# A change to a kernel

A Trainium2 kernel in Tile. Each change is traced through the code before it is run; then its result is given, and at the end why.

## The inputs

From the reference program:

~~~python
D_MODEL = 1024
BATCH = 1
SEQ = 256
DEPTH = 2
DEC_BATCH = 1
DEC_SEQ = 1024
PAST_LEN = 256
GRID_W = 64
N_EVEN = (DEPTH + 1) // 2
N_ODD = DEPTH // 2
EPS = 1e-6
ROPE_BASE = 10000.0
NEG_INF = -1e30
Q_BLOCK = 128
A_HEADS = 16
A_KV_HEADS = 4
A_HEAD_DIM = 64
A_WIDTH = A_HEADS * A_HEAD_DIM
A_KV_WIDTH = A_KV_HEADS * A_HEAD_DIM
WINDOW = 128
BLOCK = 128
B_HEADS = 4
B_HEAD_DIM = 256
B_WIDTH = B_HEADS * B_HEAD_DIM
B_CHUNK = 64
B_CONV = 3
C_HEADS = 16
C_NOPE = 64
C_ROPE = 32
C_VDIM = 64
C_Q_RANK = 384
C_KV_RANK = 256
C_WIDTH = C_HEADS * C_VDIM
AB_SIZES = [A_WIDTH, A_KV_WIDTH, A_KV_WIDTH, A_WIDTH, B_WIDTH, B_WIDTH, B_WIDTH, B_WIDTH, B_WIDTH, 4 * B_HEADS]
AB_IN = sum(AB_SIZES)
AB_SPLITS = [sum(AB_SIZES[:i + 1]) for i in range(len(AB_SIZES) - 1)]
C_SIZES = [C_Q_RANK, C_KV_RANK, C_ROPE, C_WIDTH]
C_IN = sum(C_SIZES)
C_SPLITS = [sum(C_SIZES[:i + 1]) for i in range(len(C_SIZES) - 1)]
kernel_name = "hybrid_dit_swa_mlstm_mla_step"
F32 = jnp.float32
~~~

The reference program's inputs, by name, type and shape:

~~~text
x_prompt: float32 [1, 256, 1024]
x_sample: float32 [1, 1024, 1024]
cache_a_k: float32 [1, 1, 256, 4, 64]
cache_a_v: float32 [1, 1, 256, 4, 64]
state_b_mem: float32 [1, 1, 2, 4, 256, 256]
state_b_norm: float32 [1, 1, 2, 4, 256]
state_b_max: float32 [1, 1, 2, 4]
cache_c_kv: float32 [1, 1, 256, 256]
cache_c_krope: float32 [1, 1, 256, 32]
c: float32 [1, 1024]
c_ctx: float32 [1024]
norm_g: float32 [2, 1024]
w_mod: float32 [2, 1024, 3072]
b_mod: float32 [2, 3072]
w_in_ab: float32 [1, 1024, 7696]
sink_a: float32 [1, 16]
conv_b: float32 [1, 3, 2048]
gate_bias_b: float32 [1, 16]
norm_b: float32 [1, 1024]
w_out_ab: float32 [1, 2048, 1024]
w_in_c: float32 [1, 1024, 1696]
q_norm_c: float32 [1, 384]
w_qb_c: float32 [1, 384, 1536]
kv_norm_c: float32 [1, 256]
w_kvb_c: float32 [1, 256, 2048]
w_out_c: float32 [1, 1024, 1024]
final_norm: float32 [1024]
~~~

## The kernel

This version passes the check below. Parts that the changes do not touch are left out, as marked.

~~~python
import itertools
import re
from contextlib import ExitStack
from functools import partial
import numpy as np
import concourse.bass as bass
import concourse.tile as tile
from concourse import mybir
F32 = mybir.dt.float32
F32R = mybir.dt.float32r
BF16 = mybir.dt.bfloat16
AF = mybir.ActivationFunctionType
# ... lines 13 to 22 left out
KD = D // 128
# ... lines 24 to 82 left out
class Kern:
# ... lines 84 to 105 left out
    def t(self, pool, shape, dt, tag, bufs=None):
        return pool.tile(shape, dt, tag=tag, name=self.nm(tag), **({"bufs": bufs} if bufs else {}))
    def set_psum(self, **banks):
# ... lines 109 to 112 left out
        for p in reversed(list(self.psum)):
            self.psum[p] = self.psum.pop(p)
# ... lines 115 to 124 left out
    def dma(self, out, in_):
        f = lambda a: a.bitcast(F32) if a.dtype == F32R else a
        self.nc.sync.dma_start(f(out), f(in_))
# ... lines 128 to 130 left out
    K = Kern(tc, I, O, dbg)
    with ExitStack() as ctx:
        K.const = ctx.enter_context(tc.tile_pool(name="const", bufs=1))
        K.dram = ctx.enter_context(tc.tile_pool(name="dram", bufs=1, space=DRAM))
        K.left = lambda n: tc.alloc_tile_pool(name=n, bufs=1, side="left", reuse_waits="tile")
        K.right = lambda n: tc.alloc_tile_pool(name=n, bufs=1, side="right", reuse_waits="tile")
        K.set_psum(S=6, T=2)
# ... lines 138 to 141 left out
def pipelined(gens, ahead):
    waiting = []
    for g in gens:
        for use in g:
            waiting.append(use)
            if len(waiting) > ahead:
                waiting.pop(0)()
            yield
    for use in waiting:
        use()
class Flow:
# ... lines 153 to 156 left out
    def step(self):
        for f in self.due.pop(self.now, ()):
            f()
    def drain(self):
        while self.due:
# ... lines 162 to 165 left out
    K.ident = c.tile([128, 128], F32, tag="ident", name="ident")
    K.small = c.tile([128, 5, 128], F32, tag="small", name="small")
# ... lines 168 to 170 left out
    K.vpad = unit[:, 1:5].rearrange("p (a e) -> p a e", a=2)
    K.sel = [unit[:, 1:3], unit[:, 0:2]]
    K.mhalf = c.tile([128, 1], F32, tag="mhalf", name="mhalf")
    nc.vector.memset(K.mhalf, -0.5)
class Startup:
    def __init__(self, K, sp, first, after):
        c = K.const
        self.K, self.sp, self.first, self.after = K, sp, first, after
        self.units = first.fn(first.w)
        first.w[:], after.w[:] = [None] * KD, [None] * KD
        K.condT = c.tile([128, 16], F32, tag="condT", name="condT")
        K.gcol = c.tile([128, 16], F32, tag="gcol", name="gcol")
        K.cw = c.tile([128, 3, 16], F32, tag="cw", name="cw")
        K.modd = [K.t(K.dram, [2, 3 * D], F32, f"modd{l}") for l in range(2)]
        ab = c.tile([128, 2, 2, 8], F32, tag="AB0", name="AB0")
        self.ab = ab.rearrange("p i c k -> p i k c")
        K.Bm, K.A = [ab[:, 0], None], [ab[:, 1], None]
# ... lines 188 to 193 left out
    def run(self, order, room):
        K, nc = self.K, self.K.nc
        self.G = room
        self.by = dict(a=nc.scalar, v=nc.vector, p=nc.gpsimd)
        K.flow = self
# ... lines 199 to 201 left out
        while self.kept or self.last:
            if not self.kept:
                self.kept, self.last = self.last, []
            self.kept.pop(0)()
        K.flow = None
# ... lines 207 to 218 left out
        K = self.K
        K.nc.vector.scalar_tensor_tensor(K.condT, self.th, 1.0, self.cols[:, 0:16], ALU.add, ALU.mult)
        K.condP = cond_cols(K, self.sp)
# ... lines 222 to 237 left out
    def ask(self, b, a):
        b.ask()
        self.wf[b, a] = b.wf.pop(0)
# ... lines 241 to 247 left out
        self.K.nc.scalar.activation(jk, self.x[t], AF.Square, accum_out=ss)
# ... lines 249 to 298 left out
    def C(self, q):
# ... lines 300 to 322 left out
    def t(self, ci, k, by):
        K, t, cd = self.K, self.xT[ci][:, k, :], 0 if ci < 2 else 1
        self.scaled(by, t, t, K.A[0][:, cd, k:k + 1], K.Bm[0][:, cd, k:k + 1])
# ... lines 326 to 342 left out
    def v(self, ci, j):
        u = self.units[3 * j + ci]
        u.done(u.ps)
        taken, before = self.kept.pop(), len(self.kept)
# ... lines 347 to 350 left out
def mod_steps(K, p, blocks, ahead, width=512):
# ... lines 352 to 354 left out
    def ask():
        if parts:
            l, f, k = parts.pop(0)
            w = K.t(p, [128, width], F32, "mw", ahead)
# ... lines 359 to 368 left out
    for _ in range(ahead):
        ask()
    late = None
    for l, f in blocks:
        acc = K.t(p, [128, 2, width], F32, "macc", 2)
        for k in range(KD):
            w = asked.pop(0)
# ... lines 376 to 382 left out
            if late and k == 5:
                late()
                late = None
            yield
        late = partial(total, l, f, acc)
    if late:
        late()
# ... lines 390 to 401 left out
        K.A[1], K.Bm[1] = [K.const.tile([128, 2, 8], F32, tag=f"{n}1", name=f"{n}1") for n in "AB"]
# ... lines 403 to 446 left out
class DenseBlock:
    def __init__(self, K, wp, cols, fn, bufs, width, src="w_in_ab"):
        self.K, self.wp, self.cols, self.fn, self.bufs, self.width = K, wp, cols, fn, bufs, width
# ... lines 450 to 452 left out
        K, F, a = self.K, sum(n for _, n in self.cols), 2 * self.asked
# ... lines 454 to 460 left out
    def split(self):
        K, F, wf = self.K, sum(n for _, n in self.cols), self.wf.pop(0)
# ... lines 463 to 467 left out
    def load(self):
        while len(self.w) < KD:
# ... lines 470 to 492 left out
        self.K, self.w, self.fs, self.F, self.h, self.l, self.done, self.across = K, w, fs, F, h, l, done, across
# ... lines 494 to 497 left out
        K = self.K
# ... lines 499 to 509 left out
        K = self.K
# ... lines 511 to 533 left out
        K = self.K
# ... lines 535 to 545 left out
def weave(main, n, side, total, lag=0):
    spent = 0
    for i in range(n):
        next(main, None)
        while spent * n < (i + 1 - lag) * total:
            spent += next(side, total)
    for _ in side:
        pass
class Dense:
# ... lines 555 to 559 left out
    def stream(self, n, step=0):
        for _ in range(n):
            b = self.blocks.pop(0)
# ... lines 563 to 565 left out
            for cost in b.run():
                self.t += cost if step else 0
                while step and self.t >= step:
                    next(self.mods, None)
                    self.t -= step
                yield cost
    def units(self, n):
        for _ in range(n):
            b = self.cur = self.blocks.pop(0)
# ... lines 575 to 582 left out
    def pump(self, now):
# ... lines 584 to 592 left out
        if b.wf and len(b.w) < 2 * b.bufs - KD and now >= b.when[0]:
            b.when.pop(0)
# ... lines 595 to 597 left out
def gate_row(K, p, l, cd, tag="gate"):
# ... lines 599 to 608 left out
def hT_chunk(K, l, ci, xs_tiles, tmp_pool):
# ... lines 610 to 612 left out
    A, B = K.A[l], K.Bm[l]
# ... lines 614 to 628 left out
def norm_x(K, pool, x, bufs=5):
# ... lines 630 to 644 left out
def rope(K, pool, ps, P, tok0, N, tab, rot, eng=None):
# ... lines 646 to 653 left out
def split_out(K, pool, src, P, N, scale, dh, dl, eng=None):
# ... lines 655 to 680 left out
def split_to(K, pool, src, P, N, scale, dh, dl, l=None, eng=None):
# ... lines 682 to 702 left out
def silu2_out(K, pool, ps, N, dst, tag="sz_th"):
# ... lines 704 to 708 left out
def layer_ab(K):
# ... lines 710 to 717 left out
    d["aT"] = [dram([KD, 128, 128], F32, f"aT{t}") for t in range(NT)]
# ... lines 719 to 724 left out
    K.hTh, K.hTl = [], []
    for ci, (t0, N) in enumerate(CHUNKS):
        K.hTh.append(hp.tile([128, KD, N], F32R, tag=f"hh{ci}", name=f"hTh{ci}"))
        K.hTl.append(hp.tile([128, KD, N], F32R, tag=f"hl{ci}", name=f"hTl{ci}"))
# ... lines 729 to 737 left out
    start = Startup(K, sp, blocks.pop(0), blocks[0])
# ... lines 739 to 743 left out
        K.cvp = right("conv")
    gp = tp = None
    K.set_psum(T=3, S=5)
    with K.tc.manual_schedule():
        start.run(STARTUP, room)
    K.set_psum(S=6, T=2)
# ... lines 750 to 757 left out
    K.tp = gtp = left("gtmp")
# ... lines 759 to 765 left out
    K.tp = tp
    K.y1 = [K.t(K.dram, [128, D], F32, f"y1_{t}") for t in range(NT)]
    K.y2 = [K.t(K.dram, [128, D], F32, f"y2_{t}") for t in range(NT)]
# ... lines 769 to 771 left out
    K.wat = {}
    def release():
        for pool in (stage, tp, wp):
            pool.release()
        K.ring = None
# ... lines 777 to 788 left out
        K.early = [partial(ask, 2)]
        late = [14, 15, 0, 1]
        return place_wout(K, hp, w, wt, p, late, 4, [(k, half) for half in range(2) for k in late])
    def outputs():
        return out_steps(K, at, Attention.ORDER, wt, lambda tt: gate[0 if tt < 8 else 1], lambda tt: x_src(K, tt),
                          lambda tt: ((d["bT"][tt], 0, 5), (d["bT"][tt], 5, 8, d["aT"][tt], 0, 2)), lambda tt: K.y1[tt], first)
    K.set_psum(S=3, mm=3, T=2)
    bp = left("mls")
    K.flow = Flow()
    with K.tc.manual_schedule():
        K.pairs = True
        beside_memory(K, bp, dense, 23, 230)
        K.pairs, K.spread = False, True
        bp.release()
        gp.release()
        K.set_psum(D=2, mm=3, V=1)
# ... lines 805 to 809 left out
        begin, steps = outputs()
        beside_attention(K, ap, dense, place_wout(K, hp, w, wt, stage, [8, 9, 10, 11, 12, 13], 3, bufs=2), first, steps,
                         release)
    K.flow = None
    ap.release()
    K.set_psum(S=5, T=3)
    p = left("wo2")
    wt, splits = load_wout(K, p, w, range(2, 8), early)
    for _ in steps:
        if splits:
            splits.pop(0)()
    assert not splits
    while opened:
        opened.pop().release()
    K.lat = right("hT1")
    hp = K.hp1 = right("hT2")
    K.hTh, K.hTl = [], []
    for ci, (t0, N) in enumerate(CHUNKS):
        hp = K.hp1 if ci else K.lat
        K.hTh.append(hp.tile([128, KD, N], F32R, tag=f"hh{ci}", name=f"h1Th{ci}"))
        K.hTl.append(hp.tile([128, KD, N], F32R, tag=f"hl{ci}", name=f"h1Tl{ci}"))
    wp = K.w1 = right("w1")
    sp = right("cst")
    K.cblocks = c_blocks(K)
    K.cblocks[0].load()
    xst = []
    for tt in range(NT):
        if tt in (0, 8):
            gate = gate_row(K, p, 0, tt // 8)
        y = out_tile(K, p, [(d["aT"][tt], 2, 5), (d["aT"][tt], 5, 8)], wt, gate, K.y1[tt], 3)
# ... lines 840 to 849 left out
        self.K, self.src = K, src
# ... lines 851 to 859 left out
def place_wout(K, p, src, wt, stage, ks, lag, order=None, bufs=4):
# ... lines 861 to 877 left out
def load_wout(K, p, src, ks, early):
    nc = K.nc
    K.wbufs = 2 * len(ks) + 1
# ... lines 881 to 885 left out
    def split(i):
        wf = wfs.pop(0)
# ... lines 888 to 892 left out
def out_tile(K, p, srcs, wt, gate, res, nk, each=None, xb=1, fast=False):
# ... lines 894 to 968 left out
        t0, N = CHUNKS[ci]
# ... lines 970 to 978 left out
    K.sink = ap.tile([128, 16], F32, tag="sink", name="sink")
    K.dma(K.sink, K.I["sink_a"].to_broadcast([128, 16]))
    K.mask = ap.tile([128, 768], F32, tag="mask", name="mask")
# ... lines 982 to 986 left out
        split_to(K, K.tp, ps, 128, N, None, dh, dl, l=K.sc(K.tp, [128, 512], F32R, "so_l"))
    def q_done(ci, j, ps):
        t0, N = CHUNKS[ci]
# ... lines 990 to 992 left out
        t0, N = CHUNKS[ci]
# ... lines 994 to 998 left out
class Attention:
    ORDER = (0, 1, 2, 8, 3, 4, 5, 9, 6, 7)
    LEAD = 12
    def __init__(self, K, ap):
        self.K, self.ap = K, ap
# ... lines 1004 to 1007 left out
        self.use, self.score, self.ask = {}, {}, {}
        for G in self.G:
            G.t0, G.t1 = t, t + len(G.kbs) - 1
            for i in range(len(G.kbs)):
                self.use[t + i] = G, i
# ... lines 1013 to 1041 left out
    def run(self, pump, extra):
        K, flow = self.K, self.K.flow
        for i in range(self.end + 5):
# ... lines 1045 to 1055 left out
            if i in self.use:
                G, k = self.use[i]
                G.turn(k)
                G.split(k)
            if i - 1 in self.use:
                G, k = self.use[i - 1]
# ... lines 1062 to 1070 left out
            def first():
                if i - 1 in self.use:
                    G, k = self.use[i - 1]
# ... lines 1074 to 1082 left out
class Group:
# ... lines 1084 to 1097 left out
        K, d, g, b = self.A.K, self.A.K.d, self.g, self.b
# ... lines 1099 to 1101 left out
    def load_gate(self):
        K, d, g, b = self.A.K, self.A.K.d, self.g, self.b
        self.sz = K.t(self.A.ap, [128, 2, 128], F32, "att_z", 2)
        K.dma(self.sz, d["sza"][g][:, b * 128:(b + 1) * 128].rearrange("(j p) t -> p j t", p=128))
    def scores(self, h):
        K, (kh, kl), b, off, c0 = self.A.K, self.A.kk, self.b, self.off, self.c0
# ... lines 1108 to 1115 left out
        K, ap, S = self.A.K, self.A.ap, self.D[h]
# ... lines 1117 to 1133 left out
        self.A.K.nc.scalar.activation(pv, pv, AF.Exp, bias=nm[:, i], scale=-1.0, accum_out=den[:, i])
# ... lines 1135 to 1142 left out
        K, o = self.A.K, k * 128
# ... lines 1144 to 1147 left out
        K, ap = self.A.K, self.A.ap
# ... lines 1149 to 1153 left out
        K, kb = self.A.K, self.kbs[k]
# ... lines 1155 to 1159 left out
    def out(self):
        K, nc, sz = self.A.K, self.A.K.nc, self.sz
# ... lines 1162 to 1167 left out
        def gated():
            nc.gpsimd.tensor_mul(o, o, sz)
            K.later(lambda: K.dma(K.d["aT"][self.b][2 * self.g:2 * self.g + 2].rearrange("j p t -> p j t"), o))
        K.later(gated)
def beside_attention(K, ap, dense, place, first, steps, release):
    A = Attention(K, ap)
# ... lines 1174 to 1178 left out
    def extra(i):
        nonlocal spent, left, place
        before = spent, left
        while spent < 20 and spent < max(3, (i + 1) * 10 / lead if i < lead else 10 + (i + 1 - lead) / 4):
            spent += next(units, 20)
# ... lines 1184 to 1187 left out
        if i in asks:
            next(place)
# ... lines 1190 to 1193 left out
        while i in begun or i > n + 8 and left > 10 + 145 * (A.end - i) / (A.end - n - 8):
            next(steps)
# ... lines 1196 to 1201 left out
def out_steps(K, at, tts, wt, gate, res, srcs, dst, first, nk=5):
# ... lines 1203 to 1263 left out
    K.nb = pp.tile([128, 8], F32, tag="nb", name="nb")
    nc.vector.tensor_scalar(K.nb, nb[:, 0:8], 0.5, None, ALU.mult)
    K.n0 = pp.tile([128, 2, 4, 2, 2], F32, tag="n0", name="n0")
    K.n1 = pp.tile([128, 2, 4, 2], F32, tag="n1", name="n1")
# ... lines 1268 to 1373 left out
    K.w0 = pp.tile([128, 2, 4, NT], F32, tag="w0b", name="w0b")
# ... lines 1375 to 1379 left out
    K.cols = []
# ... lines 1381 to 1413 left out
        t0, N = CHUNKS[ci]
# ... lines 1415 to 1458 left out
class Visit:
# ... lines 1460 to 1465 left out
    def __init__(self, K, bp, h, st, kept, c, dr, sample, first, last, other, turn=False):
        self.K, self.bp, self.h, self.st, self.kept = K, bp, h, st, kept
# ... lines 1468 to 1474 left out
        K, d, h, c, dr = self.K, self.K.d, self.h, self.c, self.dr
# ... lines 1476 to 1498 left out
    def load_state(self):
        K, I, h, dr = self.K, self.K.I, self.h, self.dr
        if self.first and self.sample:
            C = self.st[self.key] = K.t(self.bp, [128, 2, 258], F32, "Cs", 2)
            K.dma(C[:, :, 0:256], I["state_b_mem"][0, 0, dr, h].rearrange("(j p) e -> p j e", p=128))
            K.nc.vector.tensor_copy(C[:, :, 256:258], K.n0[:, dr, h])
# ... lines 1505 to 1512 left out
    def load_silu(self):
        if not self.other:
            self.sz = self.K.t(self.bp, [128, 256], F32, "sz", 3)
            self.K.dma(self.sz, self.part(768))
    def masked(self):
        K, nc = self.K, self.K.nc
# ... lines 1519 to 1523 left out
        K, nc = self.K, self.K.nc
# ... lines 1525 to 1540 left out
        K, nc, c, um = self.K, self.K.nc, self.c, self.um
# ... lines 1542 to 1554 left out
    def state_split(self):
        if not self.zero:
            K, C = self.K, self.st[self.key]
            self.Ch, self.Cl = [K.t(self.bp, [128, 2, 258], F32R, n, 2) for n in ("Ch", "Cl")]
            K.nc.scalar.copy(self.Ch, C)
            K.nc.vector.tensor_sub(self.Cl, C, self.Ch.bitcast(F32))
    def split(self):
        K, nc = self.K, self.K.nc
# ... lines 1563 to 1575 left out
        K = self.K
# ... lines 1577 to 1595 left out
    def update(self):
        K, nc, c = self.K, self.K.nc, self.c
        if self.renew:
            if self.zero:
                self.st[self.key] = K.t(self.bp, [128, 2, 258], F32, "Cp", 2)
            C = self.st[self.key]
            for j, o in enumerate(self.dC):
                if self.zero:
                    nc.vector.tensor_copy(C[:, j, :], o)
                else:
                    nc.vector.scalar_tensor_tensor(C[:, j, :], C[:, j, :], K.w0[:, self.dr, self.h, c:c + 1], o,
                                                   ALU.mult, ALU.add)
    def normal(self):
        K, nc, out = self.K, self.K.nc, self.H
# ... lines 1610 to 1638 left out
    def gated(self):
        if not self.other:
            K = self.K
            for j in range(2):
                s = slice(j * 128, (j + 1) * 128)
                K.nc.vector.scalar_tensor_tensor(self.hh[:, s], self.pt[:, s], K.nb[:, 2 * self.h + j:2 * self.h + j + 1],
                                                 self.sz[:, s], ALU.mult, ALU.mult)
# ... lines 1646 to 1654 left out
    def keep_state(self):
        if self.final:
            K, C, dr, h = self.K, self.st[self.key], self.dr, self.h
            K.dma(K.O["new_state_b_mem"][0, 0, dr, h].rearrange("(j p) e -> p j e", p=128), C[:, :, 0:256])
            K.nc.vector.tensor_copy(K.n1[:, dr, h], C[:, :, 256])
# ... lines 1660 to 1676 left out
def beside_memory(K, bp, dense, n, total):
# ... lines 1678 to 1682 left out
    for s in range(slots):
# ... lines 1684 to 1689 left out
        while spent * slots < (s + 1) * total:
            spent += next(units, total)
# ... lines 1692 to 1699 left out
def c_blocks(K):
    d = K.dc = {}
# ... lines 1702 to 1704 left out
    d["sz"] = [dram([128, T], F32, f"csz{j}") for j in range(8)]
    d["aT"] = [dram([KD, 128, 256], F32, f"caT{c}") for c in range(5)]
    def z_block(z, wt):
        def done(ci, j, ps):
            t0, N = CHUNKS[ci]
            silu2_out(K, K.szp, ps, N, d["sz"][2 * z + j][:, t0:t0 + N])
# ... lines 1711 to 1716 left out
def latent(K, b, tt, ps):
# ... lines 1718 to 1733 left out
    for f in K.behind.pop((b, tt), ()):
        f()
def q_latent(K, ci):
    t0, N = CHUNKS[ci]
# ... lines 1738 to 1743 left out
    t0, N = CHUNKS[ci] if ci < 3 else (0, 256)
# ... lines 1745 to 1751 left out
def q_rope(K, wr, q, ci):
    t0, N = CHUNKS[ci]
    ps = K.ps()
    products(K, ps[:, 0:N], [t[:, :, q * 128:(q + 1) * 128] for t in wr], [t[ci] for t in K.cq], 3)
    rope_out(K, ps, 128, t0, N, ci < 2, *[K.dc["qr"][s][q][:, t0:t0 + N] for s in range(2)], low=K.nc.gpsimd if ci and q > 1 else None)
# ... lines 1757 to 1771 left out
def k_rope(K, ci):
# ... lines 1773 to 1777 left out
    rope_out(K, pt, 32, t0, N, ci < 2, *[K.dc["kr"][s][:, o:o + N] for s in range(2)], **({} if ci == 1 else dict(add=K.nc.gpsimd, low=K.nc.gpsimd)))
# ... lines 1779 to 1786 left out
def layer_c(K):
    nc, I, d = K.nc, K.I, K.dc
# ... lines 1789 to 1801 left out
    K.cc = cu.tile([128, 2, 288], F32, tag="cc", name="cc")
    dense = Dense(K.cblocks)
    K.dma(K.rtab, I["k_ropec"].rearrange("p (a t) -> p a t", a=2))
    K.dma(K.cc[:, :, 0:256], I["cache_c_kv"][0, 0].rearrange("(a p) f -> p a f", p=128))
    K.dma(K.cc[:, :, 256:288], I["cache_c_krope"][0, 0].rearrange("(a p) f -> p a f", p=128))
    dense.run(1)
    ncol = K.ncol = cu.tile([128, 5], F32, tag="ncol", name="ncol")
    ps = K.psT()
    K.tr(ps[:, 0:5], qnr)
    nc.vector.tensor_scalar(ncol[:, 0:3], ps[:, 0:3], QSC, None, ALU.mult)
    nc.vector.tensor_copy(ncol[:, 3:5], ps[:, 3:5])
    dense.mods = mod_steps(K, cm, [(1, 2 * D + f) for f in range(0, D, 256)], 4, 256)
    dense.run(3, 0.8)
    for _ in dense.mods:
        pass
    cm.release()
    K.szp.release()
    p = K.cu2 = left("cu2")
    wr = [p.tile([128, 3, 512], F32R, tag=f"wr{s}", name=f"wr{s}") for s in range(2)]
    for k in range(3):
        w = K.t(p, [128, 512], F32, "rp_t", 2)
        K.dma(w.rearrange("p (h c) -> p h c", h=16),
              I["w_qb_c"][0, k * 128:(k + 1) * 128].rearrange("p (h c) -> p h c", c=96)[:, :, 64:96])
        nc.scalar.copy(wr[0][:, k], w)
        nc.gpsimd.tensor_sub(wr[1][:, k], w, wr[0][:, k].bitcast(F32))
    K.cu3 = None
    k_rope(K, 3)
    pre = [K.t(p, [128, 2, 2, 2, 64], F32, "wk", 3) for _ in range(3)]
    for w, o in zip(pre, (0, 0, 256)):
        K.dma(w, I["w_kvb_c"][0, :, o:o + 256].rearrange("(k p) (h a c) -> p k h a c", p=128, h=2, a=2))
    K.u = {}
    ckv = [[], []]
    def keys_latent(ci):
        if not ci:
            for t, nm in zip(ckv, ("hh0", "hl0")):
                whole = K.t(K.lat, [128, KD, 512], F32R, nm)
                t += [whole[:, k:k + 2, :] for k in range(0, KD, 2)]
        kv_latent(K, ci, ckv)
    K.behind = {(0, 5): [partial(q_latent, K, 0)], (0, 9): [partial(q_latent, K, 1)], (1, 1): [partial(q_latent, K, 2)]}
    for n, at in enumerate(((0, 7), (0, 8), (1, 0), (1, 2), (1, 3), (1, 4), (1, 6), (1, 8))):
        K.behind.setdefault(at, []).append(partial(q_rope, K, wr, n % 4, n // 4))
    for f, ci, at in ((k_rope, 0, (1, 5)), (k_rope, 1, (1, 9))):
        K.behind.setdefault(at, []).append(partial(f, K, ci))
    for ci, tt in ((0, 5), (3, 7), (1, 9)):
        K.behind.setdefault((1, tt), []).append(partial(keys_latent, ci))
    dense.run(2)
    K.w1.release()
    K.hp1.release()
    lp = K.lat
    spare = [t.pop().rearrange("p k (i g a d) -> p (k i) g a d", i=2, g=2, a=2) for t in ckv]
    wp = right("cw")
    sets = [right("ckv0"), right("cvr")]
    C = Mla(K, wp, cq, ckv)
    C.weights(0, pre[0])
    C.weights_v(0, pre[1:])
    K.cu3 = left("cu3")
    k_rope(K, 2)
    kv_latent(K, 2, ckv)
    for q in range(4):
        q_rope(K, wr, q, 2)
    C.add_set(sets[0])
    K.cu3.release()
    p.release()
    cu.release()
    ap = C.ap = left("catt")
    C.add_queries(ap)
    C.add_values(ap, sets[1], spare=spare)
    for c in range(3):
        C.keys(0, c)
    for c in range(3):
        if c == 2:
            C.queries(0, 0)
        for i in range(2):
            C.values(0, c, i)
    C.add_set(ap)
    K.set_psum(S=3, T=3, V=1, mm=1)
    for p in range(7):
        C.pair(p, C.fill(p))
    fin = {}
    def weights_out():
# ... lines 1882 to 1888 stand in the diff
                while late:
                    late.pop(0)()
                for pool in (sets[1], sets[0], wp, lp):
                    pool.release()
# ... lines 1893 to 1899 stand in the diff
                K.dma(wf, I["w_out_c"][0, k * 128:(k + 1) * 128, sl])
                if k >= 3 and not half:
                    places.append([K.t(p, [128, D], F32R, "w", K.wbufs) for _ in range(2)])
                def split(wf=wf, hl=[t[:, sl] for t in places[k]]):
                    nc.scalar.copy(hl[0], wf)
                    nc.gpsimd.tensor_sub(hl[1], wf, hl[0].bitcast(F32))
                late.append(split)
            yield
        K.dma(fin["fn"], I["final_norm"].unsqueeze(0).to_broadcast([128, D]))
    steps = weights_out()
    def out(tt):
        p = fin["p"]
        if tt in (0, 8):
            fin["gate"] = gate_row(K, p, 1, tt // 8)
        src = d["aT"][tt // 2][:, :, (tt % 2) * 128:(tt % 2) * 128 + 128]
        dst = K.O["y_sample"][0, tt * 128:(tt + 1) * 128] if tt < 8 else K.O["y_prompt"][0, (tt - 8) * 128:(tt - 7) * 128]
        ss = K.t(p, [128, 4], F32, "fss", 3)
        if not tt:
            K.t(p, [128, 40], F32, "fpad", 1)
        yf = K.t(p, [128, 512], F32, "fyf", 1) if tt == NT - 1 else None
        def square(sl, y, x):
            nc.scalar.activation(x[:, sl], y[:, sl], AF.Square, accum_out=ss[:, sl.start // 256:sl.start // 256 + 1])
            if tt == NT - 1 and sl.start:
                nc.gpsimd.tensor_mul(yf[:, sl.start - 512:sl.stop - 512], y[:, sl], fin["fn"][:, sl])
        y = out_tile(K, p, [(src, 0, 4), (src, 4, 8)], fin["w"], fin["gate"], K.y2[tt], 4, square, fast=tt == NT - 1)
        if not tt:
            K.t(p, [128, 40], F32, "gpad", 1)
        if tt == NT - 1:
            nc.vector.tensor_scalar(ss[:, 2:3], ss[:, 2:3], ss[:, 0:1], D * EPS, ALU.add, ALU.add)
            nc.vector.tensor_scalar(ss[:, 3:4], ss[:, 3:4], ss[:, 2:3], 1.0 / D, ALU.add, ALU.mult)
            r = K.t(p, [128, 1], F32, "fr", 4)
            nc.gpsimd.tensor_tensor(r, ss[:, 3:4], K.mhalf, ALU.pow)
            nc.vector.scalar_tensor_tensor(y[:, 0:512], y[:, 0:512], r[:, 0:1], fin["fn"][:, 0:512], ALU.mult, ALU.mult)
            nc.scalar.mul(yf, yf, r[:, 0:1])
            K.dma(dst[:, 0:512], y[:, 0:512])
            K.dma(dst[:, 512:1024], yf)
            return
        nc.vector.tensor_add(ss[:, 0:1], ss[:, 0:1], ss[:, 2:3])
        r = rstd_of(K, p, ss[:, 0:1], D, EPS, "fr")
        for n in range(0, D, 512):
# ... lines 1940 to 1946 stand in the diff
    for tt in range(4, NT):
        out(tt)
    fin["p"].release()
    ap.release()
    lq.release()
class Mla:
    SLOTS = ((3, 4, 5), (0, 1, 2), (3, 5, 0), (4, 6, 1), (0, 2, 4), (3, 5, 1), (4, 6, 3), (0, 2, 1))
    def __init__(self, K, wp, cq, ckv):
# ... lines 1955 to 1961 stand in the diff
                for par in range(2)]
        for s in range(2):
            K.dma(keys[0][s][64:96, :], kr[s])
            for o in (0, 32):
                K.dma(keys[1][s][o:o + 32, :], kr[s])
        self.KV.append(keys)
    def add_values(self, *pools, spare):
        n = 0
        tiles = []
        for pool, k in zip(pools, (3, 2)):
            tiles += [pool.tile([128, 4, 2, 2, 64], F32R, tag=f"cV{i}", name=f"cV{i}") for i in range(n, n + k)]
            n += k
        tiles[3:3] = spare
        self.V = {(p, c): tiles[i] for p, row in enumerate(self.SLOTS) for c, i in enumerate(row)}
    def add_queries(self, pool):
        K = self.K
        for c, (_, N) in enumerate(CHUNKS):
            t = [[pool.tile([128, N], F32R, tag=f"cQ{c}{par}{s}", name=f"cQ{c}{par}{s}") for s in range(2)]
                 for par in range(2)]
            for s in range(2):
                K.nc.gpsimd.tensor_scalar(t[1][s][0:32, :], K.small.rearrange("p a f -> p (a f)")[0:32, 0:N], 0.0, 1.0, ALU.mult, ALU.mult)
            self.Q.append(t)
    def weights(self, p, wk=None):
        K, wp, nc = self.K, self.wp, self.K.nc
        wq = K.t(wp, [128, 3, 2, 96], F32, "wq", 1)
        K.dma(wq, K.I["w_qb_c"][0, :, p * 192:(p + 1) * 192].rearrange("(k p) (h c) -> p k h c", p=128, h=2))
        if wk is None:
            wk = K.t(wp, [128, 2, 2, 2, 64], F32, "wk", 1)
            K.dma(wk, K.I["w_kvb_c"][0, :, p * 256:(p + 1) * 256].rearrange("(k p) (h a c) -> p k h a c", p=128, h=2, a=2))
        q = [K.t(wp, [128, 3, 2, 64], F32R, f"wq{s}", 1) for s in "hl"]
        nc.scalar.copy(q[0], wq[:, :, :, 0:64])
        nc.gpsimd.tensor_sub(q[1], wq[:, :, :, 0:64], q[0].bitcast(F32))
        kk = [K.t(wp, [128, 2, 2, 64], F32R, f"wk{s}", 1) for s in "hl"]
        nc.scalar.copy(kk[0], wk[:, :, :, 0])
        nc.gpsimd.tensor_sub(kk[1], wk[:, :, :, 0], kk[0].bitcast(F32))
        self.w[p] = [[t.rearrange("p k h c -> p k (h c)") for t in w] for w in (q, kk)]
    def weights_v(self, q, wks=None):
        K, wp, nc = self.K, self.wp, self.K.nc
        vv = [K.t(wp, [128, 2, 4, 64], F32R, f"wv{s}", 1) for s in "hl"]
        for i in range(2):
            if wks:
                wk = wks[i]
            else:
                wk = K.t(wp, [128, 2, 2, 2, 64], F32, "wk", 1)
                o = q * 512 + i * 256
                K.dma(wk, K.I["w_kvb_c"][0, :, o:o + 256].rearrange("(k p) (h a c) -> p k h a c", p=128, h=2, a=2))
            h, l = [t[:, :, 2 * i:2 * i + 2] for t in vv]
            nc.scalar.copy(h, wk[:, :, :, 1])
            nc.gpsimd.tensor_sub(l, wk[:, :, :, 1], h.bitcast(F32))
        self.wv[q] = [t.rearrange("p k h c -> p k (h c)") for t in vv]
    def spread(self, ps, dst, cols):
        for par in range(2):
            r = slice(par * 64, par * 64 + 64)
            split_sb(self.K, ps[r], *[t[r, cols] for t in dst[par]])
    def keys(self, p, c):
        ps = self.K.ps()
        products(self.K, ps, self.w[p][1], [t[c] for t in self.ckv], 2)
        self.spread(ps, self.KV[p % 2], slice(c * 512, (c + 1) * 512))
    def values(self, q, c, i):
        K = self.K
        ps = K.ps()
        for j in range(2):
            s = slice((2 * i + j) * 128, (2 * i + j + 1) * 128)
            products(self.K, ps[:, j * 256:(j + 1) * 256], [t[c][:, :, s] for t in self.ckv], self.wv[q], 2)
        src = ps.rearrange("p (j g h d) -> p j g h d", j=2, g=2, h=2)
        for g in range(2):
            v = self.V[2 * q + g, c][:, 2 * i:2 * i + 2]
            split_sb(K, src[:, :, g], v[:, :, :, 0, :], v[:, :, :, 1, :])
    def queries(self, p, ci):
        K, (t0, N) = self.K, CHUNKS[ci]
        ps = K.ps()
        products(self.K, ps[:, 0:N], self.w[p][0], [t[ci] for t in self.cq], 3)
        self.spread(ps[:, 0:N], self.Q[ci], slice(0, N))
        for par, r in ((0, 64), (1, 32)):
            h = (2 * p + par) % 4 * 32
            for s in range(2):
                K.dma(self.Q[ci][par][s][r:r + 32, :], K.dc["qr"][s][p // 2][h:h + 32, t0:t0 + N])
    def fill(self, p):
        q = (p + 1) // 2
        o = 0 if p else 8
        f = [(o, partial(self.queries, p, 1)), (o + (2 if p else 6), partial(self.queries, p, 2)), (4, partial(self.weights, p + 1))]
        if p % 2:
            f += [(8, partial(self.weights_v, q))]
            f += [(14 + 4 * i, partial(self.values, q, i // 2, i % 2)) for i in range(4)]
        elif p:
            f += [(7 + i, partial(self.values, q, 2, i)) for i in range(2)]
        f += [(12 + 6 * c, partial(self.keys, p + 1, c)) for c in range(3)]
        return sorted(f + [(33, partial(self.queries, p + 1, 0))], key=lambda x: x[0])
    def pair(self, p, fill):
        n = 0
        for _ in self.scores(p):
            self.ahead += 1
            if self.ahead > 6 and self.use_step():
                next(self.use)
            while fill and fill[0][0] <= n:
                fill.pop(0)[1]()
            n += 1
    def finish(self):
# ... lines 2060 to 2068 stand in the diff
        K, nc, ap, keys = self.K, self.K.nc, self.ap, self.KV[p % 2]
        for t0, par in ((t0, par) for t0 in range(0, T, 256) for par in range(2)):
            sample = t0 < TS
            ci = t0 // 512
            rows = slice(0, 128 if par else 96)
            Q, KK = [t[rows] for t in self.Q[ci][par]], [t[rows] for t in keys[par]]
            P = {}
            mx = K.t(ap, [128, 2, 3], F32, "cmx", 3)
            den = K.t(ap, [128, 2, 3], F32, "cden", 3)
            def part(bank, bo, b, k0, n):
                q0 = t0 - CHUNKS[ci][0] + b * 128
                qs = slice(q0, q0 + 128)
                o = bank[:, bo:bo + n]
                K.mm(o, Q[0][:, qs], KK[0][:, k0:k0 + n], True, False)
                K.mm(o, Q[0][:, qs], KK[1][:, k0:k0 + n], False, False)
                K.mm(o, Q[1][:, qs], KK[0][:, k0:k0 + n], False, True)
                return o
            def finish(b):
                st = K.t(ap, [128, 8], F32, "cst", 4)
                nm, wt, dw, rd = st[:, 0:1], st[:, 1:4], st[:, 4:7], st[:, 7:8]
                if sample:
                    nc.vector.tensor_reduce(nm, mx[:, b, :], AX.X, ALU.min)
                    nc.scalar.activation(wt, mx[:, b, :], AF.Exp, bias=nm, scale=-1.0)
                    nc.gpsimd.tensor_mul(dw, den[:, b, :], wt)
                    nc.vector.reduce_sum(rd, dw, axis=AX.X)
                    nc.vector.reciprocal(rd, rd)
                    for c in range(3):
                        pv = P[b, c]
                        nc.gpsimd.tensor_scalar(pv, pv, wt[:, c:c + 1], rd, ALU.mult, ALU.mult)
                else:
                    nc.vector.reciprocal(rd, den[:, b, 0:1])
                    nc.gpsimd.tensor_scalar(P[b, 0], P[b, 0], rd, 1.0, ALU.mult, ALU.mult)
            def both(k0, c):
                S = K.psS()
                t = K.t(ap, [128, 512], F32, "cPc", 4)
                for b in range(2):
                    part(S, b * 256, b, k0, 256)
                nc.vector.tensor_reduce(mx[:, :, c], S.rearrange("p (b k) -> p b k", b=2), AX.X, ALU.max, negate=True)
                for b in range(2):
                    P[b, c] = t[:, b * 256:(b + 1) * 256]
                    nc.scalar.activation(P[b, c], S[:, b * 256:(b + 1) * 256], AF.Exp,
                                         bias=mx[:, b, c:c + 1], accum_out=den[:, b, c:c + 1])
            def one(b, c):
                S = K.psS()
                part(S, 0, b, c * 512, 512)
                nc.vector.tensor_reduce(mx[:, b, c:c + 1], S, AX.X, ALU.max, negate=True)
                P[b, c] = K.t(ap, [128, 512], F32, "cP" + "ab"[c], 4)
                nc.scalar.activation(P[b, c], S, AF.Exp, bias=mx[:, b, c:c + 1],
                                     accum_out=den[:, b, c:c + 1])
            if sample:
                one(0, 0)
                yield
                one(0, 1)
                yield
                both(1024, 2)
                finish(0)
                yield
                one(1, 0)
                yield
                one(1, 1)
                finish(1)
            else:
                both(1280, 0)
                finish(0)
                finish(1)
            self.queue.append((p, par, t0, P))
            yield
    def uses(self):
        K, nc = self.K, self.K.nc
        pending = None
        o = sz = None
        while True:
            if not self.queue:
                yield "empty"
                continue
            p, par, t0, P = self.queue.pop(0)
# ... lines 2145 to 2151 stand in the diff
            for i in range(0, nk, 2):
                T_ = K.psT()
                for k in range(2):
                    for b in range(2):
                        s = slice((i + k) % 4 * 128, ((i + k) % 4 + 1) * 128)
                        K.tr(T_[:, k * 256 + b * 128:k * 256 + (b + 1) * 128], P[b, i // 4][:, s])
                ph = K.t(ap, [128, 512], F32R, "cph", 3)
                pl = K.t(ap, [128, 512], F32R, "cpl", 3)
                nc.scalar.copy(ph, T_)
                nc.vector.tensor_sub(pl, T_, ph.bitcast(F32))
                yield "T"
                if pending:
                    pending()
                def pending(i=i, ph=ph, pl=pl, av=av, p=p, par=par, t0=t0, kb0=kb0, nk=nk, o=o, sz=sz):
                    for k in range(2):
                        sl = slice(k * 256, (k + 1) * 256)
                        v = self.V[p, (kb0 + i) // 4][:, (kb0 + i + k) % 4, par].rearrange("p a d -> p (a d)")
                        K.mm(av[:, 0:256], v, ph[:, sl], i + k == 0, False)
                        K.mm(av[:, 0:256], v, pl[:, sl], False, i + k == nk - 1)
                    if i + 2 < nk:
                        return
                    r, oth = slice(par * 64, par * 64 + 64), slice(64 - par * 64, 128 - par * 64)
                    nc.scalar.mul(o[r], av[oth, 0:256], 0.5)
# ... lines 2175 to 2181 stand in the diff
        "cache_c_krope", "c", "c_ctx", "norm_g", "w_mod", "b_mod", "w_in_ab", "sink_a", "conv_b", "gate_bias_b",
        "norm_b", "w_out_ab", "w_in_c", "q_norm_c", "w_qb_c", "kv_norm_c", "w_kvb_c", "w_out_c", "final_norm"]
_OUTS = [("y_prompt", (1, 256, 1024)), ("y_sample", (1, 1024, 1024)), ("new_cache_a_k", (1, 1, 256, 4, 64)),
         ("new_cache_a_v", (1, 1, 256, 4, 64)), ("new_state_b_mem", (1, 1, 2, 4, 256, 256)),
         ("new_state_b_norm", (1, 1, 2, 4, 256)), ("new_state_b_max", (1, 1, 2, 4)),
         ("new_cache_c_kv", (1, 1, 256, 256)), ("new_cache_c_krope", (1, 1, 256, 32))]
def _layouts(inputs):
    inputs = {n: np.asarray(a) for n, a in inputs.items()}
    cols = [inputs["c"], inputs["c_ctx"], inputs["norm_g"], inputs["b_mod"][0, 0:2 * D], inputs["conv_b"][0],
            inputs["b_mod"][1, 0:2 * D], inputs["norm_b"], inputs["state_b_norm"][0, 0]]
    w = inputs["w_mod"][0, :, 0:2 * D].reshape(KD, 128, 2 * KD, 128)
    return {"k_cols": np.ascontiguousarray(np.concatenate([a.reshape(-1, 128) for a in cols]).T),
            "k_wmod": np.ascontiguousarray(w.transpose(2, 1, 0, 3)).reshape(2 * KD, 128, D)}
def kernel(**inputs):
    import concourse.bacc as _bacc
    from concourse.bass_utils import run_bass_kernel_spmd as _run
    nc = _bacc.Bacc("TRN2", target_bir_lowering=False, num_devices=1)
    arrays, I, O = {}, {}, {}
    feeds = {n: np.ascontiguousarray(inputs[n]) for n in _INS}
    feeds.update(_constants())
    feeds.update(_layouts(inputs))
    for n, a in feeds.items():
        arrays[f"in_{n}"] = a
        I[n] = nc.dram_tensor(f"in_{n}", a.shape, mybir.dt.from_np(a.dtype), kind="ExternalInput").ap()
    for n, shape in _OUTS:
        O[n] = nc.dram_tensor(f"out_{n}", shape, F32, kind="ExternalOutput").ap()
    with tile.TileContext(nc, schedule_with_timeline_sim=True) as tc:
        body(tc, I, O)
    r = _run(nc, [arrays], core_ids=[0])
    return tuple(r.results[0][f"out_{n}"] for n, _ in _OUTS)
~~~

## The check

Each version is built for the chip and then run in the instruction-level simulator with its race detector on. The run must end, and the outputs must be finite and agree with the reference within bounds. A version can fail by a data race, a semaphore race, a deadlock, NaN or inf, wrong values, a read of memory that it has not written, or a refusal by the build. The simulator fills memory that was never written with NaN and refuses most reads of bytes that still belong to an earlier tile. Tile gives a tile its slot at its first write; tiles of one tag take their slots in the order in which the code first writes them, while other ready work may be reordered; a deadlock over slots is found when the kernel is built.

## Change 1, to the kernel above

~~~diff
--- before.py
+++ after.py
@@ -1882,7 +1882,7 @@
         more = [K.t(lq, [128, 3, D], F32R, "cq", 2) for _ in range(2)]
         places, late = [[t[:, k, :] for t in more] for k in range(3)], []
         fin["w"] = places
-        for i in range(2 * KD + 1):
+        for i in range(2 * KD + 3):
             k, half = divmod(i, 2)
             sl = slice(half * 512, half * 512 + 512)
             if i == 6:
@@ -1893,7 +1893,7 @@
                 p = fin["p"] = right("fin")
                 fin["fn"] = p.tile([128, D], F32, tag="fn", name="fn")
                 K.wbufs = 12
-            while len(late) > (0 if i < 6 else KD if i < 12 else 2 * KD - i):
+            while len(late) > (0 if i < 6 else KD - 1 if i < 2 * KD else 3 * (2 * KD + 2 - i)):
                 late.pop(0)()
             if i < 2 * KD:
                 wf = K.t(wp, [128, 512], F32, "wqwk"[2 * half:2 * half + 2], 1) if k < 3 else K.t(p, [128, 512], F32, "w", 12)
@@ -1940,7 +1940,7 @@
             sl = slice(n, n + 512)
             nc.vector.scalar_tensor_tensor(y[:, sl], y[:, sl], r[:, 0:1], fin["fn"][:, sl], ALU.mult, ALU.mult)
             K.dma(dst[:, sl], y[:, sl])
-    C.pair(7, [(0, partial(C.queries, 7, 1)), (2, partial(C.queries, 7, 2)), *[(4 + i, partial(next, steps, None)) for i in range(18)],
+    C.pair(7, [(0, partial(C.queries, 7, 1)), (2, partial(C.queries, 7, 2)), *[(4 + i, partial(next, steps, None)) for i in range(20)],
                (24, partial(out, 0)), (29, partial(out, 1)), (34, partial(out, 2)), (39, partial(out, 3))])
     C.finish()
     K.ps = K.psS
@@ -1955,7 +1955,7 @@
         self.K, self.wp, self.cq, self.ckv = K, wp, cq, ckv
         self.w, self.KV, self.Q, self.queue = {}, [], [], []
         self.wv = {}
-        self.use, self.ahead, self.tail = self.uses(), 0, None
+        self.use, self.ahead, self.tail, self.late = self.uses(), 0, None, None
     def add_set(self, pool):
         K, kr, n = self.K, self.K.dc["kr"], len(self.KV)
         keys = [[pool.tile([128, 1536], F32R, tag=f"cK{n}{par}{s}", name=f"cK{n}{par}{s}") for s in range(2)]
@@ -2060,9 +2060,16 @@
         while self.use_step():
             next(self.use)
         self.tail()
+        if self.late:
+            self.late.pop()()
     def use_step(self):
         if next(self.use) == "empty":
             return False
+        if self.late:
+            self.late[0] -= 1
+            if not self.late[0]:
+                self.late.pop()()
+                self.late = None
         self.ahead -= 1
         return True
     def scores(self, p):
@@ -2145,7 +2152,7 @@
             ap = self.ap
             if not par:
                 o = K.t(ap, [128, 256], F32, "co", 1)
-                sz = K.t(ap, [128, 256], F32, "csz", 2)
+                sz = K.t(ap, [128, 256], F32, "csz", 3)
                 K.dma(sz, K.dc["sz"][p][:, t0:t0 + 256])
             kb0, nk = (0, 10) if t0 < TS else (10, 2)
             av = K.psV()
@@ -2175,7 +2182,9 @@
                     nc.vector.scalar_tensor_tensor(o[r], av[r, 0:256], 0.5, o[r], ALU.mult, ALU.add)
                     if par:
                         nc.gpsimd.tensor_mul(sz, o, sz)
-                        K.dma(K.dc["aT"][t0 // 256][p], sz)
+                        if self.late:
+                            self.late.pop()()
+                        self.late = [2, partial(K.dma, K.dc["aT"][t0 // 256][p], sz)]
                 self.tail = pending
                 yield "V"
 _INS = ["x_prompt", "x_sample", "cache_a_k", "cache_a_v", "state_b_mem", "state_b_norm", "state_b_max", "cache_c_kv",
~~~

### Trace

1. Hunks in order.
- `weights_out` loop: 17 trips become 19.
- The pop threshold for `late` changes. It touches tag `"w"` (12 slots) in pool `fin`, and `places`.
- `C.pair(7, ...)`: 18 calls of `next(steps)` become 20, at n = 4..23.
- `Mla.__init__`: new attribute `self.late`.
- `finish` and `use_step`: a stored call fires after two use steps, or at the end.
- `uses`: tag `"csz"` goes from 2 to 3 slots, 1024 B more per partition in `catt`.
- The DMA of `sz` into DRAM `aT[t0 // 256][p]` is stored instead of issued.

2. Trip count. The generator yields once per trip, so 19 yields, and the 20th `next` runs `K.dma(fin["fn"], ...)`. The list holds `(4 + i ...)` for i = 0..19, so n = 4..23. Does the norm weight arrive before its reader? The 20th call is at n = 23 and `(24, partial(out, 0))` follows. The list stays in ascending order, which `fill[0][0] <= n` needs. For trips 16..18, k is 8 or 9, but `K.I["w_out_c"][0, k * 128...]` and `places[k]` stand under `if i < 2 * KD`, so no index leaves its range.

3. Splits against the 12 slots of `"w"`. With KD = 8 the threshold is 0 for i < 6, 7 for i = 6..15, then 6, 3, 0. Trip 6 empties `late` through `while late:`.
- Trips 6..13 add eight `wf`: 8 slots.
- Trip 14: length 8 > 7, so split 6 writes two tiles of `places[3]` (10 slots), its `wf` ends (9), and `wf` 14 makes 10.
- Trip 15: split 7 uses the same two tiles, frees one, adds one: 10.
- Trip 16: split 8 peaks at 12, then 11; split 9 leaves 10.
- Trip 17: split 10 peaks at 12, then 11; split 11 gives 10; split 12 gives 12, then 11.
- Trip 18: split 13 gives 10; split 14 gives 12, then 11; split 15 gives 10.

The maximum is 12, so no first write waits for a slot whose release comes later in the code. Each `wf` frees after the copy and subtract of its own split.

4. Are all weights split before `out(0)` multiplies? Trip 18 is at n = 22 and pops to 0. `out(0)` is at n = 24. The first three k still split one trip after their loads, the first at n = 5, after `queries(7, 1)` at n = 0 and `queries(7, 2)` at n = 2 have read the `"cq"` tiles. The pool releases stay at trip 6, n = 10. Pair 6's last pending product runs at n = 6, by the lag in step 5. Pair 7 reads V slots (0, 2, 1), which lie in `ap`, and keys `KV[1]`, also in `ap`. Nothing released is read again.

5. The lag of the uses. `ahead` rises once per score yield and falls once per use step, so use step u stands at score yield u + 6. A sample element has nk = 10 and takes five steps; it also takes five score yields. A prompt element takes one of each. In pair 7, element (t0 = 0, par 0) is used at n = 6..10 and par 1 at n = 11..15. The last `pending` of par 1 runs in the second `next` at n = 16 and stores `[2, partial]`.

6. Counter. At n = 17, `self.late[0] -= 1` gives 1. At n = 18 it gives 0; `pop()` takes the last entry, the partial, and the DMA issues. `late` becomes None. The partial's destination is evaluated at once and `sz`, `p`, `t0` are default arguments of `pending`, so later rebinding in `uses` does not reach it.

7. Could `out` read `aT` in DRAM before the deferred write stands in the code? That would give the reader an unwritten row. `out(0)` at n = 24 and `out(1)` at n = 29 read `aT[0]`, whose last row is issued at n = 18. `out(2)` at n = 34 and `out(3)` at n = 39 read `aT[1]`, whose last row comes ten steps later, n = 28. `out(4)` onward follow `C.finish()`. Every write precedes its reader in the code, so the dependency is the usual write then read; the completion semaphore covers landing, which the Trainium skill's DMA page requires between two dependent DMAs.

8. Short elements at a pair's end. Let the prompt's par 0 be step s. In its second `next`, the t0 = 768 store is made. Step s+1 decrements to 1, and its second `next` runs the pending of prompt par 0, which stores nothing. Step s+2 first runs `next(self.use)`, which allocates the next pair's `sz` and starts its load; only then does the counter reach 0 and the 768 DMA issue. Live `csz` tiles at that load: 768, prompt, new. That is three, and `"csz", 3` has exactly three slots. With two, the load would need a slot whose last reader comes later. The second `next` of s+2 stores the prompt's DMA, fired at s+4. The following `sz` is loaded at s+12. No slot deadlock arises.

9. The end. In pair 7 the queue empties after the prompt's par 1 step, with the 768 store at count 1. An "empty" return leaves it untouched. `self.tail()` is the prompt par 1 product: `if self.late: self.late.pop()()` issues 768, then the prompt's is stored. `finish` pops it after `tail`. Both stand before `ap.release()` and before `out(6)`..`out(9)`. None is lost.

10. Engines. `sz` is multiplied on gpsimd from SBUF operands as before; the store remains an SBUF to DRAM DMA from the sync queue. `sz` is neither written again nor re-slotted before that DMA, by step 8. No PSUM access changes.

11. Space, while `lat` and `wp` still live.
- `catt`: queries 20480, three V tiles 12288, keys 24576, `co` 1024, `csz` 3072, three P tags 24576, `cph` and `cpl` 12288, small 320: 98624.
- `lat`: 32768.
- `wp`: 2304 + 2048 + 3072 + 2048 + 4096 = 13568.
- Sets: 24576 + 8192.

Sum: 177728. If `cq` is [3, 1280] twice, 30720 more gives 208448. The visible constants (`ident`, `small` and small tiles) add about 3700, near 212160 of about 212,800. The allocations of `lq` and some constants are left out, so the total is not exact; the printed lines fit, with a small margin. The `fin` phase drops 79104 B of this and adds 4096 + 49152 plus the gate row, `fyf`, small tiles and the `out_tile` buffers whose lines are left out.

12. Weighing. Order, counter, slots and final flush all close. The riskiest new access is the late read of `sz` by its DMA across a pair boundary, closed by `sz = K.t(ap, [128, 256], F32, "csz", 3)`; the `aT` reads close through n = 18 against 24 and n = 28 against 34. The remaining doubt is the extra 1024 B, a build refusal if hidden tiles exceed the margin. The forecast is a pass.

Verdict before the run: it passes the check (chance of passing: 86 in 100).

### Result

The version passed the check. It also gave the right result on a Trainium2 chip.

## Why change 1 passed

A near version produced NaN or inf:

~~~text
NonfiniteError: caT3_4130_19318 has 16384 nan elements, 25%
~~~

From that version to this one:

~~~diff
--- before.py
+++ after.py
@@ -2183,4 +2183,6 @@
                     if par:
                         nc.gpsimd.tensor_mul(sz, o, sz)
+                        if self.late:
+                            self.late.pop()()
                         self.late = [2, partial(K.dma, K.dc["aT"][t0 // 256][p], sz)]
                 self.tail = pending
~~~

The change delays each store of `sz` into `aT`, and `self.late` has room for only one. The order most easily breaks at the end of pair 7. There the store for t0 = 768 is made during the use step of prompt par 0. The step of prompt par 1 counts it down to 1, and then the queue is empty. An `"empty"` return in `use_step` leaves the count alone. `self.tail()` then runs the product of prompt par 1, which makes the next store. The line `if self.late: self.late.pop()()` ahead of `self.late = [2, ...]` issues the 768 store first, and the same test in `finish` issues the prompt's.

The near version lacks those two lines, so the assignment drops the 768 store of p = 7 and its row of `aT[3]` keeps the simulator's NaN fill. The message fits: `out(6)` reads `(src, 4, 8)`, which is 4 × 128 × 128 = 65536 elements, and one missing row is 16384, or 25%. The message names the tensor and the share; that the row is p = 7 follows from the code. In earlier pairs the count reaches 0 in the same use step that makes the prompt's store, between its two `next` calls and so ahead of the assignment, and nothing is lost there. The deciding rule comes from the code: a deferred call held in a single place must be issued before it is replaced.

The trace in hindsight. The forecast was right. Step 9 decided it: it followed the empty queue into `self.tail()`, found the 768 store still at count 1 and named the flush that issues it. Step 8 closed the three live `csz` tiles.

The recount gives a peak of 12 slots of `"w"`, `aT` rows issued at n = 18 and 28 against reads at 24 and 34, and 177728 bytes in step 11.

Step 11 rested in part on left-out lines: the shape of `cq` was assumed and some constants were not printed. The pass settles the doubt about the extra 1024 bytes. Step 12 ranked the `csz` boundary as riskiest and left the final flush in the list of closed points, though the near version failed exactly there.

To carry over. When a change defers a store into a single holder, check at every assignment to that holder whether the earlier call has been issued. Look above all at the end, where an empty queue stops the countdown and a tail call makes one more store.
